# A change to a kernel

A Trainium2 kernel in raw Bass. Each change is traced through the code before it is run; then its result is given, and at the end why.

## The inputs

From the reference program:

~~~python
D_MODEL = 1024
BATCH = 1
SEQ = 128
DEPTH = 2
DEC_BATCH = 1
DEC_SEQ = 1024
PAST_LEN = 256
F32 = jnp.float32
GRID_W = 64
EPS = 1e-6
D_FF = 4 * D_MODEL
MIX_WIDTH = D_MODEL
N_EVEN = (DEPTH + 1) // 2
N_ODD = DEPTH // 2
N_DIR = 2
ATT_HEADS = 8
ATT_KV_HEADS = 2
HEAD_DIM = 64
ATT_WIDTH = ATT_HEADS * HEAD_DIM
ATT_KV_WIDTH = ATT_KV_HEADS * HEAD_DIM
ATT_GROUP = ATT_HEADS // ATT_KV_HEADS
ROPE_THETA = 10000.0
ROPE_PAIRS_PER_AXIS = HEAD_DIM // 4
Q_BLOCK = 128
MLSTM_HEADS = 4
MLSTM_HD = 128
MLSTM_WIDTH = MLSTM_HEADS * MLSTM_HD
MLSTM_CHUNK = 128
M_INIT = -1e30
LRU_WIDTH = 512
LRU_BLOCKS = 8
LRU_BD = LRU_WIDTH // LRU_BLOCKS
LRU_C = 8.0
CONV_W = 4
CONV_LEFT = 2
GLA_HEADS = 4
GLA_DK = 64
GLA_DV = 128
GLA_KW = GLA_HEADS * GLA_DK
GLA_WIDTH = GLA_HEADS * GLA_DV
GLA_RANK = 16
GLA_TAU = 16.0
GLA_CHUNK = 64
EVEN_SIZES = (ATT_WIDTH, ATT_KV_WIDTH, ATT_KV_WIDTH, MLSTM_WIDTH, MLSTM_WIDTH, MLSTM_WIDTH, MLSTM_WIDTH, N_DIR * MLSTM_HEADS, N_DIR * MLSTM_HEADS)
~~~

The reference program's inputs, by name, type and shape:

~~~text
x_prompt: float32 [1, 128, 1024]
x_sample: float32 [1, 1024, 1024]
cache_attn_k: float32 [1, 1, 2, 256, 64]
cache_attn_v: float32 [1, 1, 2, 256, 64]
state_mlstm_C: float32 [1, 1, 2, 4, 128, 128]
state_mlstm_n: float32 [1, 1, 2, 4, 128]
state_mlstm_m: float32 [1, 1, 2, 4]
state_lru_h: float32 [1, 1, 2, 512]
state_gla_S: float32 [1, 1, 2, 4, 64, 128]
c: float32 [1, 1024]
c_ctx: float32 [1024]
ada_w: float32 [2, 1024, 6144]
ada_b: float32 [2, 6144]
norm_mix_pre: float32 [2, 1024]
norm_mix_post: float32 [2, 1024]
norm_ffn_pre: float32 [2, 1024]
norm_ffn_post: float32 [2, 1024]
w_out: float32 [2, 1024, 1024]
ffn_w1: float32 [2, 1024, 4096]
ffn_w2: float32 [2, 4096, 1024]
w_in_even: float32 [1, 1024, 2832]
attn_q_norm: float32 [1, 64]
attn_k_norm: float32 [1, 64]
mlstm_i_bias: float32 [1, 2, 4]
mlstm_f_bias: float32 [1, 2, 4]
mlstm_norm: float32 [1, 512]
w_in_odd: float32 [1, 1024, 2592]
lru_conv_w: float32 [1, 4, 512]
lru_conv_b: float32 [1, 512]
lru_w_r: float32 [1, 2, 8, 64, 64]
lru_b_r: float32 [1, 2, 512]
lru_w_i: float32 [1, 2, 8, 64, 64]
lru_b_i: float32 [1, 2, 512]
lru_lambda: float32 [1, 2, 512]
gla_w_lr: float32 [1, 2, 16, 256]
gla_b_lr: float32 [1, 2, 256]
gla_norm: float32 [1, 512]
~~~

## The kernel

This version passes the check below. Parts that the changes do not touch are left out, as marked.

~~~python
from contextlib import ExitStack
import numpy as np
import concourse.bass as bass
from concourse import mybir
F32 = mybir.dt.float32
F32R = mybir.dt.float32r
ALU = mybir.AluOpType
ACT = mybir.ActivationFunctionType
AX = mybir.AxisListType
ds = bass.ds
P = 128
D = 1024
KD = D // P
SAMPLE_TILES, TILES = 8, 9
T = TILES * P
CTX = 8
# ... lines 17 to 22 left out
MH, MD = 4, 128
GH, GK, GV = 4, 64, 128
# ... lines 25 to 31 stand in the diff
NG = FF // FG
TB = 384
# ... lines 34 to 46 left out
    def link(self, ins):
        self.mark(ins)
        self.sync()
def trunk(nc, A):
    st = ExitStack()
    with st:
        slab = st.enter_context(nc.sbuf_tensor("slab", [P, 212800 // 4], F32))
        K = 1024
        SBUF0 = 16512
        CONST, AT0, WT0, RAW0, SCR0, END = 0, 14 * K, 86 * K, 154 * K, 170 * K, 170 * K + 38 * K - 230
        class Region:
            def __init__(self, start, end):
                self.at, self.end = start, end
            def __call__(self, name, shape, dt=F32):
                n = 4 * int(np.prod(shape[1:]))
                t = nc.alloc_sbuf_tensor_at(name, shape, dt, offset=SBUF0 + self.at)
                self.at += (n + 31) // 32 * 32
                assert self.at <= self.end, (name, self.at, self.end)
                return t
        sem = lambda name: st.enter_context(nc.semaphore(name))
        STAGE_SEMS = [36, 30, 15]
        stage_sets = [[sem(f"stage{b}_{n}") for n in range(STAGE_SEMS[b])] for b in range(3)]
        class Stage:
            def __init__(self, which, first=0):
                self.set = stage_sets[which][first:]
                self.names = {}
            def __call__(self, name):
                self.names[name] = self.set[len(self.names)]
                return self.names[name]
        psum = st.enter_context(nc.psum_tensor("psum", [P, 8, 512], F32))
# ... lines 77 to 88 left out
        gate_row_at = (const.at + 31) // 32 * 32
        gate_row = const("gate_row", [P, 2, D])
        relu_t = Region(gate_row_at, AT0)("relu_t", [P, 3, TB])
        AT = Region(AT0, WT0)("AT", [P, 2, KD, T], F32R)
# ... lines 93 to 98 left out
        ATf = AT[:].bitcast(F32)
# ... lines 100 to 102 left out
        sem_of = Stage(0)
# ... lines 104 to 119 left out
        def next_stage(eng, name, clear=()):
            barrier(eng, name)
            eng.drain()
            for which in clear:
                for s in stage_sets[which]:
                    nc.gpsimd.sem_clear(s)
# ... lines 126 to 145 left out
        COLUMNS = [(0, 512 * n) for n in range(4)] + [(1, 5120), (1, 5632)]
# ... lines 147 to 154 left out
        def col_load(sp, n):
            l, at = COLUMNS[n]
# ... lines 157 to 180 left out
        def col_keep(dve, n):
            l, at = COLUMNS[n]
# ... lines 183 to 190 left out
        def slot_source(q):
            l, at = (0, 2048 + 512 * q) if q < 8 else (1, 512 * (q - 8))
# ... lines 193 to 195 left out
        def ada_load(sp, q, h):
            l, at = slot_source(q)
# ... lines 198 to 214 left out
        def ada_products(pe, q):
# ... lines 216 to 218 left out
            for who in range(2):
                for m in range(4):
                    at = 256 + 2 * m + who
                    mm = nc.tensor.matmul(psum[:, 6 + s, at:at + 1], ada_acc[:, s, who, m * P:(m + 1) * P], ones[:, 0:1], start=True, stop=True)
            mm.then_inc(ada_sum[s], 1)
        def ada_keep(dve, q):
            l, at = slot_source(q)
# ... lines 226 to 254 left out
        def staged(eng, first, second, chain=None, per=0):
# ... lines 256 to 271 left out
        xs = [x_all, nc.dram_tensor("x_1", [TILES, P, D], F32, kind="Internal").ap(), nc.dram_tensor("x_2", [TILES, P, D], F32, kind="Internal").ap(),
              nc.dram_tensor("x_3", [TILES, P, D], F32, kind="Internal").ap(), A["y_all"]]
# ... lines 274 to 305 left out
        def norm_tensor(pe):
            B = norm_mix
# ... lines 308 to 338 left out
        def norm_scalar(act, chain):
            nc.scalar.preload_act_table_set("natural_log_exp_and_others")
            B = norm_mix
# ... lines 342 to 350 left out
            def keep(t):
                b, n = norm_unit(t)
                act.wait_ge(proj_sum[b], n + 1)
                if n:
                    act.wait_ge(proj_out[b], 16 * n)
                nc.scalar.activation(stage[b][:, :], psum[:, b, :], ACT.Copy).then_inc(proj_kept[b], 1)
# ... lines 357 to 371 left out
        def norm_vector(dve, chain):
            B = norm_mix
# ... lines 374 to 411 left out
        def gate_vector(dve, l, sub, diag=None, part=range(4)):
            diag = diag or (diag_mix, diag_ffn)[sub]
            for u in part:
                n = 4 * (2 * l + sub) + u
                if u >= 2:
                    dve.wait_ge(row_sum, n - 1)
                for k in range(4):
                    ins = nc.vector.tensor_scalar(diag[:, u % 2, k, :], ident[:, :], post_scale[:, l, sub, 4 * (u % 2) + k, u // 2:u // 2 + 1], None, ALU.mult)
                ins.then_inc(diag_ready, 1)
        def gate_tensor(pe, l, sub, diag=None, part=range(4), bank=6):
            diag = diag or (diag_mix, diag_ffn)[sub]
            for u in part:
                n = 4 * (2 * l + sub) + u
                pe.wait_ge(diag_ready, n + 1)
                if n >= 2:
                    pe.wait_ge(row_kept, n - 1)
                nc.tensor.matmul(psum[:, bank + u % 2, :], ones[:, :], diag[:, u % 2, :, :].rearrange("p k n -> p (k n)"), start=True, stop=True).then_inc(row_sum, 1)
        def gate_scalar(act, l, sub, part=range(4), bank=6):
            for u in part:
                n = 4 * (2 * l + sub) + u
                act.wait_ge(row_sum, n + 1)
                nc.scalar.activation(gate_row[:, u // 2, (u % 2) * 512:(u % 2 + 1) * 512], psum[:, bank + u % 2, :], ACT.Copy).then_inc(row_kept, 1)
        w_in = sem("w_in")
        w_high = sem("w_high")
        w_low = sem("w_low")
# ... lines 437 to 449 left out
        def load_group(sp, g):
            src, width = group_source(g)
            if g:
                sp.wait_ge(w_low, g)
            sp.dma_start(RAW[:, 0:KD * width].rearrange("p (k n) -> p k n", k=KD), src).then_inc(w_in, 16)
        def split_high(act, g, part=(0, 1)):
# ... lines 456 to 463 left out
        def split_low(pool, g, parts=1):
# ... lines 465 to 471 left out
            ins.then_inc(w_low, 1)
        proj_sum = [sem(f"proj_sum{s}") for s in range(3)]
        proj_kept = [sem(f"proj_kept{s}") for s in range(3)]
        proj_out = [sem(f"proj_out{s}") for s in range(3)]
        stage = [Region(at, end)(f"stage{n}", [P, 512]) for n, (at, end) in enumerate(
            ((WT0 + 64 * K, RAW0), (WT0 + 66 * K, RAW0), (gate_row_at + 8 * K, AT0)))]
        feat = [nc.dram_tensor("feat_even", [TILES, P, 2832], F32, kind="Internal").ap(),
# ... lines 479 to 485 stand in the diff
                return kind, 3, P
            return kind, max(1, width // P), min(P, width)
        def uses_before(l, c):
            return sum(group_shape(ll, cc)[1] for ll in range(LAYERS) for cc in range(N_GROUPS) if (ll, cc) < (l, c))
        def units(c, l=0):
            return 3 * group_shape(l, c)[1]
        def units_before(c):
            return sum(units(cc, 1) for cc in range(1, c))
# ... lines 494 to 510 left out
        def proj_unit(pe, l, c, i, s):
            kind, iters, feats = group_shape(l, c)
            g, width = 8 * l + c, GROUPS[l][c][1]
            for k in range(KD):
                for n, (a, b) in enumerate(PASSES):
                    first, last = k == 0 and n == 0, k == KD - 1 and n == 2
                    if kind == "T":
                        rows_ = slice(i * TB + s * P, i * TB + (s + 1) * P) if isinstance(i, int) else ds(i * TB + s * P, P)
                        mm = nc.tensor.matmul(psum[:, s, 0:width], AT[:, a, k, rows_], wt(g, b, width)[:, k, :], start=first, stop=last)
                    else:
                        cols_ = slice(i * P, i * P + feats) if isinstance(i, int) else ds(i * P, feats) if iters > 1 else slice(0, feats)
                        mm = nc.tensor.matmul(psum[0:feats, s, 0:TB], wt(g, a, width)[:, k, cols_], AT[:, b, k, s * TB:(s + 1) * TB], start=first, stop=last)
            mm.then_inc(proj_sum[s], 1)
        def proj_tensor(pe, l):
            for c in range(1, N_GROUPS):
                kind, iters, feats = group_shape(l, c)
                base = uses_before(l, c)
                pe.wait_ge(w_low, 8 * l + c + 1)
                for u in range(units(c, l)):
# ... lines 530 to 535 stand in the diff
                        continue
                    for q in products_at(c, u):
                        ada_products(pe, q)
# ... lines 539 to 544 stand in the diff
                if q:
                    ada_keep(dve, q - 1)
            ada_keep(dve, SLOTS - 1)
        def proj_scalar(act, chain, l):
            if l:
                lru_rate_scalar(act, chain)
            for c in range(1, N_GROUPS):
# ... lines 552 to 556 left out
                w = width if kind == "T" else TB
                def evacuate(i, s):
                    act.wait_ge(proj_sum[s], i + (base + 1))
                    act.wait_ge(proj_out[s], 16 * i + 16 * base)
                    nc.scalar.activation(stage[s][0:feats, 0:w], psum[0:feats, s, 0:w], ACT.Copy, scale=scale).then_inc(proj_kept[s], 1)
                for u in range(units(c, l)):
# ... lines 563 to 572 stand in the diff
                    sp.wait_ge(at_low[s], (5, 4)[s])
                for q, h in ((0, 0), (0, 1), (1, 0), (1, 1)):
                    ada_load(sp, q, h)
            for c in range(1, N_GROUPS):
                kind, iters, feats = group_shape(l, c)
                g, (c0, width, _), base = 8 * l + c, GROUPS[l][c], uses_before(l, c)
                if l == 0 and c + 2 < 6:
                    load_group(sp, g + 2)
                def out(i, s):
                    sp.wait_ge(proj_kept[s], i + (base + 1))
                    if kind == "T":
                        sp.dma_start(feat[l][ds(i * 3 + s, 1), :, c0:c0 + width].rearrange("a p n -> (a p) n"), stage[s][:, 0:width]).then_inc(proj_out[s], 16)
                    else:
                        sp.dma_start(featT[l][ds(i + FIRST_F[l][c], 1), 0:feats, s * TB:(s + 1) * TB].rearrange("a p n -> (a p) n"),
                                     stage[s][0:feats, 0:TB]).then_inc(proj_out[s], 16)
# ... lines 588 to 596 stand in the diff
                        for n in range(N_FIRST, N_FIRST + 2):
# ... lines 598 to 602 left out
            for s in range(3):
                sp.wait_ge(proj_out[s], 16 * uses_before(l, N_GROUPS))
# ... lines 605 to 712 left out
        def w_raw(g):
            at = 2048 * ((g + 1) % 2)
# ... lines 715 to 1111 left out
        def mlp_scalar(act, l):
            def keep(p, g, dst):
                act.wait_ge(f_done, step_nth(p, g))
                nc.scalar.activation(in_blocks(dst), both_banks(x_bank(g)), ACT.Copy).then_inc(x_kept, 1)
# ... lines 1116 to 1569 left out
        KEYS = PAST + SAMPLE_TILES * P
# ... lines 1571 to 1619 left out
        sem_of = Stage(1)
# ... lines 1621 to 1767 left out
        sem_of = Stage(0)
# ... lines 1769 to 1804 left out
        def mlqk_sync(sp):
            def chunk_load(v):
                s = v % 2
                for d in range(2):
                    tile = passing(v)[d]
                    if v >= 2:
                        sp.wait_ge(u_sum, nth(d, v - 2) + 1)
                    sp.dma_start(ml_k[s][d][:].rearrange("p h n -> p (h n)"), feat[0][tile, :, 1296:1808]).then_inc(ml_in[s][d], 16)
                    sp.dma_start(ml_q[s][d][:, :, :], featT[0][:, :, tile * P:(tile + 1) * P].rearrange("h p t -> p h t")).then_inc(ml_in[s][d], 16)
                    sp.dma_start(ml_wi[s][d][:].rearrange("p h n -> p (h n)"), wi_rows[d][tile:tile + 1, :].to_broadcast([P, 512])).then_inc(ml_in[s][d], 16)
                    sp.dma_start(ml_v[s][d][:, :, 0:MD], feat[0][tile, :, 1808:2320].rearrange("p (h n) -> p h n", h=4)).then_inc(ml_in[s][d], 16)
# ... lines 1816 to 2129 left out
        def att_tensor(pe):
# ... lines 2131 to 2155 left out
            def turned_scores(n, kt):
# ... lines 2157 to 2165 left out
                at = KEYS if t == CTX else kt * P
# ... lines 2167 to 2352 left out
        sem_of = Stage(1)
# ... lines 2354 to 2375 left out
        def out_sync(sp, l):
            B = norm_mix
# ... lines 2378 to 2403 left out
        def out_tensor(pe, l):
            B = norm_mix
# ... lines 2406 to 2464 left out
        def out_scalar(act, chain, l):
            B = norm_mix
# ... lines 2467 to 2563 left out
        def out_vector(dve, chain, l):
            B = norm_mix
# ... lines 2566 to 2640 left out
        LT = CX + P
# ... lines 2642 to 2648 stand in the diff
        l_g = l_xp[:, 2:LT + 2]
# ... lines 2650 to 2665 left out
        lru_out = nc.dram_tensor("lru_out", [4, P, T], F32, kind="Internal").ap()
        sem_of = Stage(0)
# ... lines 2668 to 2670 left out
        l_sum, l_gate, l_a_ready, l_sig, l_tanh, l_w_ready, l_sqrt = (sem_of(n) for n in ("l_sum", "l_gate", "l_a_ready", "l_sig", "l_tanh", "l_w_ready", "l_sqrt"))
        l_inner, l_gelu_tanh, l_gelu = (sem_of(n) for n in ("l_inner", "l_gelu_tanh", "l_gelu"))
# ... lines 2673 to 2680 stand in the diff
            sp.dma_start(l_conv[:, :, :], A["lru_conv"]).then_inc(l_const_in, 16)
            sp.dma_start(l_h0[:, :, :], A["lru_h0"]).then_inc(l_const_in, 16)
        def lru_x_load(sp, c):
# ... lines 2684 to 2687 left out
            if c >= 2:
                sp.wait_ge(l_gelu, c - 1)
            for u in (c, c + 4, c + 8):
                sp.wait_ge(proj_out[u % 3], 16 * (unit_nth(u) + 1))
            for part in range(2):
                tok_, pad = TOK[part], SPARE[part]
                sp.dma_start(l_xp[:, pad.start + 2:pad.stop + 2], featT[1][c][:, tok_]).then_inc(l_x_in, 16)
        def lru_mat_load(sp, c):
            if c:
                sp.wait_ge(l_sum, 4 * c)
            else:
                sp.wait_ge(l_clear, 1)
            sp.dma_start(l_mat[:, :, :], A["lru_mat"][c]).then_inc(l_mat_in, 16)
        def lru_gate_load(sp, c):
            sp.wait_ge(l_conv_ready, min(c + 2, 4))
            for s in range(3):
                sp.wait_ge(proj_out[s], 16 * (uses_before(1, 1) + c + 1))
            for part in range(2):
                tok_, pad = TOK[part], SPARE[part]
                sp.dma_start(l_g[:, pad], featT[1][c + 4][:, tok_]).then_inc(l_g_in, 16)
        def lru_store(sp, c):
            sp.wait_ge(l_out_ready, c + 1)
            for part in range(2):
# ... lines 2711 to 2726 stand in the diff
            sp.dma_start(A["new_h"], l_last[:, :, :]).then_inc(l_states_out, 16)
            sp.wait_ge(l_stored, 128)
            sp.wait_ge(l_states_out, 16)
        def lru_gate(pe, n, g):
            c, d = n // 2, n % 2
            pe.wait_ge(l_mat_in, 16 * (c + 1))
            pe.wait_ge(l_conv_ready, c + 1)
            if 2 * n + g:
                pe.wait_ge(l_gate, 2 * n + g)
            for b in range(3):
# ... lines 2737 to 2755 stand in the diff
                nc.scalar.activation(dst[:].rearrange("p (b n) -> p b n", b=3), psum[:, 3:6, 0:W3], ACT.Exp, scale=-1.0,
                                     bias=l_bias[:, c:c + 1, 2 * d + g]).then_inc(l_gate, 1)
                act.wait_ge(l_gate, 2 * n + g + 1)
            if k == 0:
                nc.scalar.preload_act_table_set("natural_log_exp_and_others")
# ... lines 2761 to 2771 left out
            elif k == 2:
                if n:
                    act.wait_ge(l_u, n)
# ... lines 2775 to 2789 left out
        def lru_vector(dve, chain):
# ... lines 2791 to 2814 left out
            def tile_out(c):
# ... lines 2816 to 2821 left out
                dve.wait_ge(l_gelu, c + 1)
# ... lines 2823 to 2836 left out
            for n in range(ROUNDS):
# ... lines 2838 to 2849 left out
                if d:
                    dve.wait_ge(l_gelu_tanh, c + 1)
                    nc.vector.scalar_tensor_tensor(l_t[:, :], l_t[:, :], 1.0, l_g, ALU.add, ALU.mult).then_inc(l_gelu, 1)
                dve.wait_ge(l_sqrt, n + 1)
                nc.vector.tensor_tensor(l_w[:, :], l_i[:, :], l_w[:, :], ALU.mult).then_inc(l_u, 1)
                dve.wait_ge(l_u, n + 1)
# ... lines 2856 to 2861 left out
        GT = P + 1
        glB = Region(SCR0, END)
# ... lines 2864 to 2981 stand in the diff
                nc.vector.tensor_scalar(mid[:, :, :], gate_sum[:, :, :, P // 2], sign / TAU, None, ALU.mult)
# ... lines 2983 to 2992 left out
        gl_S = glU("gl_S", [P, 4, 2 * P])
# ... lines 2994 to 2997 left out
        gt_decay = [both(f"gt_decay{s}", [P, 2], glU) for s in range(2)]
        gl_ring = [gl_E, both("gl_E_second", [P, 4, P], glU)]
        gt_W = [both("gt_W", [P, 4, P], glU), both("gt_W_odd", [P, 4, P], glW)]
        sem_of = Stage(0)
# ... lines 3002 to 3004 left out
            two(n) for n in ("wi_in", "wi_V", "wi_D", "wi_E", "wi_F", "wi_mm", "wi_put", "wi_o"))
# ... lines 3006 to 3012 stand in the diff
        T_BANK = 6
# ... lines 3014 to 3022 left out
        def chunk_load(sp, v):
            s = v % 2
            if v >= 2:
                sp.wait_ge(wi_o[s], v // 2)
            cols_ = slice(v * P, (v + 1) * P)
            for n, at in enumerate((10, 8, 10)):
                sp.dma_start(gl_kqk[s][:, 2 * n:2 * n + 2, :], featT[1][at:at + 2, :, cols_].rearrange("a p t -> p a t")).then_inc(wi_in[s], 16)
            sp.dma_start(gl_v[s][:, :], feat[1][v, :, 1536:2048]).then_inc(wi_in[s], 16)
        def backward_load(sp, v):
            tile = passing(v)[1]
            cols_ = slice(tile * P, (tile + 1) * P)
            if v:
                sp.wait_ge(gt_weighed[1], v)
            for n, at in enumerate((10, 8)):
                sp.dma_start(gt_kq[:, 2 * n:2 * n + 2, :], featT[1][at:at + 2, :, cols_].rearrange("a p t -> p a t")).then_inc(gt_in, 16)
            if v:
# ... lines 3039 to 3045 stand in the diff
                backward_load(sp, v)
                if v + 1 < TILES:
                    chunk_load(sp, v + 1)
            for d in range(2):
                sp.wait_ge(gt_S_new[d], TILES)
            for par in range(2):
                sp.dma_start(A["new_S"][par], gl_S[64 * par:64 * par + 64, :, par * P:(par + 1) * P]).then_inc(S_out, 16)
            sp.wait_ge(S_out, 32)
        def chunk_gpsimd(pool):
# ... lines 3055 to 3068 left out
            def copies(v):
                s = v % 2
                if v >= 2:
                    pool.wait_ge(wi_D[1], 3 * (v - 1))
# ... lines 3073 to 3079 stand in the diff
                for step in range(2, NL + 1):
                    B, p = LEVELS[step - 1], step % 2
                    H = B // 2
                    E, V = halves(exponents(v, step)[:, :, :], B), halves(gl_V[s][:, :, :], B)
# ... lines 3084 to 3093 left out
        def chunk_scalar(act):
# ... lines 3095 to 3114 left out
            def keep_o(v):
                act.wait_ge(wi_o[v % 2], v // 2 + 1)
                nc.scalar.activation(h_sum[:, :, v * P:(v + 1) * P], psum[:, O_BANK, :].rearrange("p (h n) -> p h n", h=4), ACT.Copy, scale=GK ** -0.5).then_inc(o_kept, 1)
            def widest(v):
                exponents_free(act, v, 1)
                E = exponents(v, 1)
                for q in range(4):
                    V = gate_sum[:, q, v, 1 - q // 2:GT - q // 2]
# ... lines 3123 to 3128 stand in the diff
                    if step == 1:
                        widest(v)
                    else:
                        act.wait_ge(wi_D[p], per_level(v, step) + 1 if p == 0 else 3 * v + (step - 1) // 2)
                        E = exponents(v, step)[:, :, :]
# ... lines 3134 to 3136 left out
                        state_exp(v, 0, 1)
                    if step == 4:
# ... lines 3139 to 3144 stand in the diff
                    if step == 7:
                        keep_kT(v)
        def chunk_vector(dve):
            def factors(v, step):
                s, B, p = v % 2, LEVELS[step - 1], step % 2
                H = B // 2
                F, E, G = halves(gl_F[p][:, :, :], B), halves(exponents(v, step)[:, :, :], B), halves(gl_kqk[s][:, :, :], B)
# ... lines 3152 to 3154 left out
                nc.vector.tensor_tensor(F[:, :, :, H:B], E[:, :, :, H:B], G[:, 2:6, :, H:B], ALU.mult).then_inc(wi_F[p], 1)
# ... lines 3156 to 3179 left out
                else:
                    nc.vector.tensor_scalar(hs, part, GK ** -0.5, None, ALU.mult).then_inc(gt_b_kept, 1)
# ... lines 3182 to 3187 stand in the diff
                    dve.wait_ge(wi_o[v % 2], v // 2 + 1)
                for ct in range(2):
                    for par in range(2):
                        r, c = slice(64 * par, 64 * par + 64), slice(par * P, (par + 1) * P)
                        S = gl_S[r, 2 * d + ct, c]
                        ins = nc.vector.scalar_tensor_tensor(S, S, gt_decay[v % 2][d][r, ct:ct + 1], psum[r, U_BANK[d], (2 * ct + par) * P:(2 * ct + par + 1) * P], ALU.mult, ALU.add)
# ... lines 3194 to 3199 left out
            def behind(v, step):
# ... lines 3201 to 3203 left out
                elif step == 5:
                    new_state(v, 0)
                    if v == SAMPLE_TILES - 1:
                        for d in range(2):
                            dve.wait_ge(gt_S_new[d], SAMPLE_TILES)
                        nc.vector.memset(gl_S[:, :, :], 0.0).then_inc(S_reset, 1)
                        dve.wait_ge(S_reset, 1)
                elif step == 6:
                    if not o_is_first(v):
                        add_o(v)
# ... lines 3214 to 3222 stand in the diff
                        factors(v, step + 2)
                    if step == 0 and v:
# ... lines 3225 to 3232 left out
        def chunk_tensor(pe):
            def level(v, step):
# ... lines 3235 to 3238 left out
                for ct in range(2):
                    for d, first in ((0, True), (1, False)) if step else ((0, True),):
                        for par in range(2):
# ... lines 3242 to 3246 left out
                            B = LEVELS[step - 1]
# ... lines 3248 to 3250 left out
                            F = gl_F[p][r, 2 * d + ct, :]
                            mm = nc.tensor.matmul(blocks(out)[:, :, cols], F, blocks(F)[:, :, cols], start=True, stop=True)
                mm.then_inc(wi_mm[p], 1)
            def turn_keys(v):
# ... lines 3255 to 3258 left out
                    for ct in range(2):
                        mm = nc.tensor.transpose(psum[:, T_BANK, (2 * d + ct) * P:(2 * d + ct + 1) * P], gt_W[v % 2][d][:, ct, :], ident[:, :])
# ... lines 3261 to 3266 stand in the diff
                    mm = nc.tensor.matmul(psum[:, bank, 2 * ct * P:2 * (ct + 1) * P], gt_W[v % 2][d][:, 2 + ct, :], gl_S[:, 2 * d + ct, :], start=(stop or ct == 0), stop=stop)
                return mm
# ... lines 3269 to 3284 left out
                    mm = nc.tensor.matmul(psum[:, O_BANK, h * P:(h + 1) * P], wsum[s][:, 2 * (h % 2) + h // 2, :], gl_v[s][:, h * P:(h + 1) * P], start=False, stop=(h == 3))
                mm.then_inc(wi_o[s], 1)
# ... lines 3287 to 3293 stand in the diff
                for step in range(2, NL + 1):
# ... lines 3295 to 3305 left out
        def mixer_sync(sp, l):
            if l == 0:
                gates_sync(sp)
                next_stage(sp, "mLSTM gates")
                mlqk_sync(sp)
                next_stage(sp, "mLSTM chunks and norms")
# ... lines 3312 to 3319 stand in the diff
            if l == 0:
                gates_gpsimd(pool)
                next_stage(pool, "mLSTM gates", clear=(1, 2))
                mlqk_gpsimd(pool)
                next_stage(pool, "mLSTM chunks and norms", clear=(0,))
# ... lines 3325 to 3332 stand in the diff
            if l == 0:
                gates_scalar(act, chain)
                next_stage(act, "mLSTM gates")
                mlqk_scalar(act, chain)
                next_stage(act, "mLSTM chunks and norms")
# ... lines 3338 to 3345 stand in the diff
            if l == 0:
                gates_tensor(pe)
                next_stage(pe, "mLSTM gates")
                mlqk_tensor(pe)
                next_stage(pe, "mLSTM chunks and norms")
# ... lines 3351 to 3358 stand in the diff
            if l == 0:
                gates_vector(dve, chain)
                next_stage(dve, "mLSTM gates")
                mlqk_vector(dve, chain)
                next_stage(dve, "mLSTM chunks and norms")
# ... lines 3364 to 3371 stand in the diff
        @block.sync
# ... lines 3373 to 3386 left out
        def _(pool):
# ... lines 3388 to 3390 left out
            for l in range(LAYERS):
                proj_gpsimd(pool, l)
                next_stage(pool, f"in-projection {l}", clear=(0,))
                mixer_gpsimd(pool, l)
# ... lines 3395 to 3401 stand in the diff
        @block.scalar
# ... lines 3403 to 3453 left out
def mixer_arrays(i, cols):
# ... lines 3455 to 3481 left out
    a["gla_w"], a["gla_b"] = np.tile(w, (4, 1, 1)), cols(i["gla_b_lr"][0]).reshape(P, 4)
# ... lines 3483 to 3489 left out
def column_order():
    sizes = [HEADS * HD, KV * HD, KV * HD, 512, 512, 512, 512, 8, 8]
    at = np.cumsum([0] + sizes)
    q = np.concatenate([np.arange(h * HD, (h + 1) * HD) for j in range(4) for h in (j, j + 4)])
    part = [np.arange(at[i], at[i + 1]) for i in range(9)]
# ... lines 3495 to 3526 left out
~~~

## The check

Each version is built for the chip and then run in the instruction-level simulator with its race detector on. The run must end, and the outputs must be finite and agree with the reference within bounds. A version can fail by a data race, a semaphore race, a deadlock, NaN or inf, wrong values, a read of memory that it has not written, or a refusal by the build. The simulator fills memory that was never written with NaN and refuses most reads of bytes that still belong to an earlier tile.

## Change 1, to the kernel above

~~~diff
--- before.py
+++ after.py
@@ -25,7 +25,7 @@
 RANK = 16
 LW = 512
 EVEN_GROUPS = [(0, 512, "T"), (512, 272, "T"), (784, 512, "F"), (1296, 512, "T"), (1808, 512, "T"), (2320, 512, "T")]
-ODD_GROUPS = [(0, 512, "F"), (512, 512, "F"), (1024, 512, "F"), (1536, 512, "T"), (2048, 512, "T"), (2560, 32, "F")]
+ODD_GROUPS = [(0, 512, "F"), (512, 512, "F"), (2560, 32, "F"), (1024, 512, "F"), (1536, 512, "T"), (2048, 512, "T")]
 GROUPS = [EVEN_GROUPS, ODD_GROUPS]
 N_GROUPS = 6
 FG = 256
@@ -479,7 +479,7 @@
                 nc.dram_tensor("feat_odd", [TILES, P, 2592], F32, kind="Internal").ap()]
         featT = [nc.dram_tensor("featT_even", [4, P, T], F32, kind="Internal").ap(),
                  nc.dram_tensor("featT_odd", [13, P, T], F32, kind="Internal").ap()]
-        FIRST_F = [{2: 0}, {0: 0, 1: 4, 2: 8, 5: 12}]
+        FIRST_F = [{2: 0}, {0: 0, 1: 4, 2: 12, 3: 8}]
         def group_shape(l, c):
             _, width, kind = GROUPS[l][c]
             if kind == "T":
@@ -530,6 +530,7 @@
                     i, s = u // 3, u % 3
                     if l:
                         lru_tensor(pe, units_before(c) + u)
+                        decay_tensor(pe, units_before(c) + u)
                     pe.wait_ge(proj_kept[s], i + base)
                     proj_unit(pe, l, c, i, s)
                     if l:
@@ -539,6 +540,7 @@
         def proj_vector(dve, chain, l):
             if l:
                 lru_vector(dve, chain)
+                decay_vector(dve, chain)
                 return
             for q in range(SLOTS):
                 ada_latent(dve, q)
@@ -563,10 +565,13 @@
                     evacuate(u // 3, u % 3)
                     if l:
                         lru_scalar(act, chain, units_before(c) + u)
+                        decay_scalar(act, chain, units_before(c) + u)
         def proj_gpsimd(pool, l):
             for c in range(1, N_GROUPS):
                 if (l, c) != (0, 5):
                     split_low(pool, 8 * l + c + 1, 4 if l else 1)
+            if l:
+                decay_gpsimd(pool)
         def proj_sync(sp, l):
             if l == 0:
                 for s in range(2):
@@ -588,9 +593,10 @@
                 for u in range(units(c, l)):
                     out(u // 3, u % 3)
                     if l:
-                        if u == 3 and c + 2 < 7:
+                        if u == min(3, units(c, l) - 1) and c + 2 < 7:
                             load_group(sp, g + 2)
                         lru_sync(sp, units_before(c) + u)
+                        decay_sync(sp, units_before(c) + u)
                         continue
                     if (c, u) == (5, 1):
                         sp.wait_ge(*group_done(4))
@@ -2642,7 +2648,8 @@
         W3 = LT // 3
         SPARE = [slice(0, NS), slice(CX, LT)]
         TOK = [slice(0, NS), slice(NS, T)]
-        LRU_FROM, LRU_EVERY, ROUNDS = 1, 5, 8
+        LRU_AT = [1, 5, 10, 14, 19, 23, 27, 31, 35]
+        ROUNDS = 8
         lruB = Region(SCR0, END)
         lruA = Region(gate_row_at, gate_row_at + 8 * K)
         l_xp = lruB("l_xp", [P, LT + 3])
@@ -2673,8 +2680,7 @@
         l_u, l_scanned, l_out_ready, l_stored, l_states, l_states_out = (sem_of(n) for n in ("l_u", "l_scanned", "l_out_ready", "l_stored", "l_states", "l_states_out"))
         GELU_A, GELU_B = 0.044715, float(np.sqrt(2.0 / np.pi))
         def lru_at(v):
-            n, k = (v - LRU_FROM) // LRU_EVERY, (v - LRU_FROM) % LRU_EVERY
-            return (n, k) if 0 <= n < ROUNDS else (None, None)
+            return [(n, v - LRU_AT[n]) for n in range(ROUNDS) if 0 <= v - LRU_AT[n] <= 4]
         def lru_const_sync(sp):
             sp.dma_start(l_bias[:, :, :], A["lru_bias"]).then_inc(l_const_in, 16)
             sp.dma_start(l_lam[:, :, :], A["lru_lam"]).then_inc(l_const_in, 16)
@@ -2711,16 +2717,16 @@
                 sp.dma_start(lru_out[c][:, TOK[part]], l_h[:, SPARE[part]]).then_inc(l_stored, 16)
         def lru_sync(sp, v):
             for c in range(4):
-                at = LRU_FROM + 2 * LRU_EVERY * c
-                if c == 1 and v == LRU_FROM + 1:
+                at, next_at = LRU_AT[2 * c + 1], LRU_AT[2 * c + 2]
+                if c == 1 and v == LRU_AT[0] + 1:
                     lru_x_load(sp, 1)
-                if v == at + LRU_EVERY + 1:
+                if v == at + 1:
                     lru_gate_load(sp, c)
-                if v == at + LRU_EVERY + 2 and c + 1 < 4:
+                if v == at + 2 and c + 1 < 4:
                     lru_mat_load(sp, c + 1)
-                if v == at + 2 * LRU_EVERY and c + 2 < 4:
+                if v == next_at and c + 2 < 4:
                     lru_x_load(sp, c + 2)
-                if v == at + 2 * LRU_EVERY + 2:
+                if v == next_at + 2:
                     lru_store(sp, c)
         def lru_end_sync(sp):
             sp.wait_ge(l_states, 4)
@@ -2737,19 +2743,19 @@
                 mm = nc.tensor.matmul(psum[:, 3 + b, 0:W3], l_mat[:, 2 * d + g, :], l_xc[c % 2][:, b * W3:(b + 1) * W3], start=True, stop=True)
             mm.then_inc(l_sum, 1)
         def lru_tensor(pe, v):
-            n, k = lru_at(v)
-            if k == 0:
-                lru_gate(pe, n, 0)
-            if k == 2:
-                lru_gate(pe, n, 1)
+            for n, k in lru_at(v):
+                if k == 0:
+                    lru_gate(pe, n, 0)
+                if k == 2:
+                    lru_gate(pe, n, 1)
         def lru_rate_scalar(act, chain):
             act.wait_ge(l_abs, 1)
             chain.link(nc.scalar.activation(l_rate[:, :, :], l_rate[:, :, :], ACT.Exp))
             nc.scalar.activation(l_rate[:, :, :], l_rate[:, :, :], ACT.Ln, bias=ones[:, 0:1]).then_inc(l_soft, 1)
         def lru_scalar(act, chain, v):
-            n, k = lru_at(v)
-            if n is None:
-                return
+            for n, k in lru_at(v):
+                lru_step_scalar(act, chain, n, k)
+        def lru_step_scalar(act, chain, n, k):
             c, d = n // 2, n % 2
             def exp_gate(dst, g):
                 act.wait_ge(l_sum, 2 * n + g + 1)
@@ -2864,118 +2870,120 @@
         gate_sum = glB("gate_sum", [P, 4, TILES, GT])
         gl_shared = glB.at
         gl_log = glB("gl_log", [P, 4, TILES, GT])
+        xc_at, i_at = SCR0 + 4640, SCR0 + 3 * 4640
+        gl_x = Region(xc_at, xc_at + 4640)("gl_x", [P, T])
+        gl_w = Region(SCR0, SCR0 + 2 * K)("gl_w", [P, 4, P])
+        gl_xp = Region(i_at, i_at + 4640)("gl_xp", [P, T], F32R)
+        mat_at = gate_row_at + 4640
+        gl_wp = Region(mat_at, mat_at + 2 * K)("gl_wp", [P, 4, P], F32R)
         glR = Region(RAW0, SCR0)
-        gl_x = glR("gl_x", [P, T])
-        gl_w = glR("gl_w", [P, 4, P])
-        gl_xp = glR("gl_xp", [P, T], F32R)
-        gl_wp = glR("gl_wp", [P, 4, P], F32R)
-        gl_b = glR("gl_b", [P, 4])
-        gl_keep = Region(WT0 + 56 * K, RAW0)("gl_keep", [P, TILES, GT])
+        gl_keep = glR("gl_keep", [P, TILES, GT])
+        gl_diag = glR("gl_diag", [P, 2, 4, P])
         glU = Region(WT0 + 32 * K, WT0 + 56 * K)
-        gate_end = glU("gate_end", [P, 4, TILES])
-        gate_mid = [glU(f"gate_mid{n}", [P, 4, TILES]) for n in range(2)]
-        sem_of = Stage(1)
-        gl_in = sem_of("gl_in")
-        gl_x_in = sem_of("gl_x_in")
+        bias_at = CONST + 2 * 512 + 768
+        glE = Region(bias_at, bias_at + 768)
+        gl_b = glE("gl_b", [P, 4])
+        gate_end = glE("gate_end", [P, 4, TILES])
+        gate_mid = [glE(f"gate_mid{n}", [P, 4, TILES]) for n in range(2)]
+        sem_of = Stage(2)
+        gl_in, gl_x_in = sem_of("gl_in"), sem_of("gl_x_in")
         gl_w_high, gl_w_low, gl_x_high, gl_x_low = (sem_of(n) for n in ("gl_w_high", "gl_w_low", "gl_x_high", "gl_x_low"))
-        gl_clear = sem_of("gl_clear")
-        gl_keep_ready = sem_of("gl_keep_ready")
-        gl_z = [sem_of(f"gl_z{n}") for n in range(2)]
-        gl_z_kept = [sem_of(f"gl_z_kept{n}") for n in range(2)]
-        gl_abs = sem_of("gl_abs")
-        gl_soft = sem_of("gl_soft")
-        gl_scanned = sem_of("gl_scanned")
+        gl_keep_ready, gl_z, gl_z_kept, gl_abs, gl_soft, gl_scanned = (
+            sem_of(n) for n in ("gl_keep_ready", "gl_z", "gl_z_kept", "gl_abs", "gl_soft", "gl_scanned"))
         lru_back = sem_of("lru_back")
+        gl_go = sem_of("gl_go")
+        X_AT, W_AT, PARTS_AT, Z_AT, ROWS_AT = 30, 35, 36, 38, 42
         QUADS = [slice(32 * n, 32 * n + 32) for n in range(4)]
-        def decay_sync(sp):
-            for rows_ in QUADS:
-                sp.dma_start(gl_x[rows_, :], featT[1][12, 0:32, :]).then_inc(gl_x_in, 16)
-            sp.dma_start(gl_w[:, :, :], A["gla_w"]).then_inc(gl_in, 16)
-            sp.dma_start(gl_b[:, :], A["gla_b"]).then_inc(gl_in, 16)
-            sp.wait_ge(gl_clear, 1)
-            chunk_load(sp, 0)
-            backward_load(sp, 0)
-            sp.wait_ge(S_clear, 1)
-            for par in range(2):
-                sp.dma_start(gl_S[64 * par:64 * par + 64, :, par * P:(par + 1) * P], A["gla_S"][par]).then_inc(S_in, 16)
-            for c in range(4):
-                sp.dma_start(ATf[:, 1, c, :], lru_out[c]).then_inc(lru_back, 16)
-            sp.wait_ge(lru_back, 64)
+        def decay_sync(sp, v):
+            if v == X_AT:
+                sp.dma_start(gl_b[:, :], A["gla_b"]).then_inc(gl_in, 16)
+                sp.wait_ge(l_u, 6)
+                for s in range(3):
+                    sp.wait_ge(proj_out[s], 16 * uses_before(1, 3))
+                for rows_ in QUADS:
+                    sp.dma_start(gl_x[rows_, :], featT[1][12, 0:32, :]).then_inc(gl_x_in, 16)
+            if v == W_AT:
+                sp.wait_ge(l_gelu, 4)
+                sp.dma_start(gl_w[:, :, :], A["gla_w"]).then_inc(gl_in, 16)
         def decay_gpsimd(pool):
-            nc.gpsimd.memset(gate_sum[:, :, :, 0:1], 0.0).then_inc(gl_clear, 1)
+            pool.wait_ge(w_low, 15)
             nc.gpsimd.memset(gl_keep[:, :, :], 1.0).then_inc(gl_keep_ready, 1)
-            nc.gpsimd.memset(gl_S[:, :, :], 0.0).then_inc(S_clear, 1)
             pool.wait_ge(gl_keep_ready, 1)
             nc.gpsimd.memset(gl_keep[:, :, 0:1], 0.0).then_inc(gl_keep_ready, 1)
-        def decay_tensor(pe):
-            gate_tensor(pe, 1, 0)
-            pe.wait_ge(gl_w_high, 1)
-            pe.wait_ge(gl_w_low, 2)
-            pe.wait_ge(gl_x_high, 1)
-            pe.wait_ge(gl_x_low, 1)
-            for n in range(4):
-                if n > 1:
-                    pe.wait_ge(gl_z_kept[n % 2], n // 2)
+        def decay_tensor(pe, v):
+            n = v - Z_AT
+            if n == 0:
+                pe.wait_ge(gl_w_high, 1)
+                pe.wait_ge(gl_w_low, 2)
+                pe.wait_ge(gl_x_high, 1)
+                pe.wait_ge(gl_x_low, 1)
+                pe.wait_ge(l_gate, 2 * ROUNDS)
+            if 0 <= n < 4:
+                pe.wait_ge(gl_z_kept, n)
                 for b in range(3):
-                    mm = nc.tensor.matmul(psum[:, 3 * (n % 2) + b, 0:TB], gl_wp[:, n, :], gl_xp[:, b * TB:(b + 1) * TB], start=True, stop=True)
-                mm.then_inc(gl_z[n % 2], 1)
+                    mm = nc.tensor.matmul(psum[:, 3 + b, 0:TB], gl_wp[:, n, :], gl_xp[:, b * TB:(b + 1) * TB], start=True, stop=True)
+                mm.then_inc(gl_z, 1)
+            if v in (ROWS_AT, ROWS_AT + 1):
+                part = v - ROWS_AT
+                gate_tensor(pe, 1, 0, gl_diag, part=range(2 * part, 2 * part + 2))
         flat_t = lambda a: a.rearrange("p t n -> p (t n)")
-        def decay_scalar(act, chain):
+        def decay_scalar(act, chain, v):
             def keep(n):
-                act.wait_ge(gl_z[n % 2], n // 2 + 1)
+                act.wait_ge(gl_z, n + 1)
                 nc.scalar.activation(gate_sum[:, n, :, :].rearrange("p (b t) n -> p b t n", b=3)[:, :, :, 1:GT],
-                                     psum[:, 3 * (n % 2):3 * (n % 2) + 3, 0:TB].rearrange("p b (t n) -> p b t n", t=3), ACT.Identity,
-                                     bias=gl_b[:, n:n + 1]).then_inc(gl_z_kept[n % 2], 1)
+                                     psum[:, 3:6, 0:TB].rearrange("p b (t n) -> p b t n", t=3), ACT.Identity,
+                                     bias=gl_b[:, n:n + 1]).then_inc(gl_z_kept, 1)
             def softplus(n):
                 act.wait_ge(gl_abs, n + 1)
-                log = flat_t(gl_log[:, n, :, :])
+                log = gl_log[:, n, :, 1:GT]
                 chain.link(nc.scalar.activation(log, log, ACT.Exp))
                 nc.scalar.activation(log, log, ACT.Ln, bias=ones[:, 0:1]).then_inc(gl_soft, 1)
-            nc.scalar.preload_act_table_set("natural_log_exp_and_others")
-            gate_scalar(act, 1, 0, [0])
-            act.wait_ge(gl_in, 32)
-            nc.scalar.activation(gl_wp[:, :, :], gl_w[:, :, :], ACT.Copy).then_inc(gl_w_high, 1)
-            gate_scalar(act, 1, 0, [1])
-            act.wait_ge(gl_x_in, 64)
-            nc.scalar.activation(gl_xp[:, :], gl_x[:, :], ACT.Copy).then_inc(gl_x_high, 1)
-            gate_scalar(act, 1, 0, [2, 3])
-            keep(0)
-            keep(1)
-            softplus(0)
-            keep(2)
-            softplus(1)
-            keep(3)
-            softplus(2)
-            softplus(3)
+            if v == PARTS_AT:
+                act.wait_ge(gl_x_in, 64)
+                act.wait_ge(l_u, ROUNDS)
+                nc.scalar.activation(gl_xp[:, :], gl_x[:, :], ACT.Copy).then_inc(gl_x_high, 1)
+                act.wait_ge(gl_in, 32)
+                act.wait_ge(l_sum, 2 * ROUNDS)
+                nc.scalar.activation(gl_wp[:, :, :], gl_w[:, :, :], ACT.Copy).then_inc(gl_w_high, 1)
+                nc.scalar.preload_act_table_set("natural_log_exp_and_others")
+            n = v - (Z_AT - 1)
+            if 0 <= n < 4:
+                keep(n)
+            if 0 <= n - 1 < 4:
+                softplus(n - 1)
+            if v in (ROWS_AT, ROWS_AT + 1):
+                part = v - ROWS_AT
+                gate_scalar(act, 1, 0, range(2 * part, 2 * part + 2))
         def decay_vector(dve, chain):
-            dve.wait_ge(gl_clear, 1)
             def magnitude(n):
-                dve.wait_ge(gl_z_kept[n % 2], n // 2 + 1)
-                z = flat_t(gate_sum[:, n, :, :])
-                nc.vector.scalar_tensor_tensor(flat_t(gl_log[:, n, :, :]), z, -1.0, z, ALU.mult, ALU.min).then_inc(gl_abs, 1)
+                dve.wait_ge(gl_z_kept, n + 1)
+                z = gate_sum[:, n, :, 1:GT]
+                nc.vector.scalar_tensor_tensor(gl_log[:, n, :, 1:GT], z, -1.0, z, ALU.mult, ALU.min).then_inc(gl_abs, 1)
             def sums(n):
-                log = flat_t(gl_log[:, n, :, :])
+                log = gl_log[:, n, :, 1:GT]
+                chain.link(nc.vector.memset(gl_log[:, n, :, 0:1], 0.0))
                 dve.wait_ge(gl_soft, n + 1)
-                chain.link(nc.vector.scalar_tensor_tensor(log, flat_t(gate_sum[:, n, :, :]), 0.0, log, ALU.min, ALU.subtract))
-                chain.link(nc.vector.memset(gl_log[:, n, :, 0:1], 0.0))
+                chain.link(nc.vector.scalar_tensor_tensor(log, gate_sum[:, n, :, 1:GT], 0.0, log, ALU.min, ALU.subtract))
                 dve.wait_ge(gl_keep_ready, 2)
-                nc.vector.tensor_tensor_scan(flat_t(gate_sum[:, n, :, :]), flat_t(gl_keep[:, :, :]), log, 0.0, ALU.mult, ALU.add).then_inc(gl_scanned, 1)
+                nc.vector.tensor_tensor_scan(flat_t(gate_sum[:, n, :, :]), flat_t(gl_keep[:, :, :]), flat_t(gl_log[:, n, :, :]), 0.0, ALU.mult, ALU.add).then_inc(gl_scanned, 1)
             gl_wpf, gl_xpf = gl_wp[:].bitcast(F32), gl_xp[:].bitcast(F32)
-            gate_vector(dve, 1, 0, part=[0, 1, 2])
+            dve.wait_ge(gl_x_high, 1)
+            nc.vector.tensor_tensor(gl_xp[64:128, :], gl_x[64:128, :], gl_xpf[64:128, :], ALU.subtract).then_inc(gl_x_low, 1)
             dve.wait_ge(gl_w_high, 1)
             for rows_ in (QUADS[1], QUADS[3]):
                 nc.vector.tensor_tensor(gl_wp[rows_, :, :], gl_w[rows_, :, :], gl_wpf[rows_, :, :], ALU.subtract).then_inc(gl_w_low, 1)
-            gate_vector(dve, 1, 0, part=[3])
-            dve.wait_ge(gl_x_high, 1)
-            nc.vector.tensor_tensor(gl_xp[64:128, :], gl_x[64:128, :], gl_xpf[64:128, :], ALU.subtract).then_inc(gl_x_low, 1)
             magnitude(0)
+            dve.wait_ge(w_low, 15)
+            gate_vector(dve, 1, 0, gl_diag, part=[0, 1])
             magnitude(1)
             sums(0)
             magnitude(2)
             sums(1)
+            dve.wait_ge(l_stored, 32 * 4)
             magnitude(3)
             sums(2)
             sums(3)
+            gate_vector(dve, 1, 0, gl_diag, part=[2, 3])
             dve.wait_ge(gl_scanned, 4)
             nc.vector.tensor_scalar(gate_end[:, :, :], gate_sum[:, :, :, P], 1.0 / TAU, None, ALU.mult)
             for mid, sign in zip(gate_mid, (1.0, -1.0)):
@@ -3006,7 +3014,7 @@
         o_kept = sem_of("o_kept")
         gt_exp, gt_weighed, gt_u, gt_S_new = (two(n) for n in ("gt_exp", "gt_weighed", "gt_u", "gt_S_new"))
         gt_in, gt_turned, gt_kT_kept, gt_b, gt_b_kept = (sem_of(n) for n in ("gt_in", "gt_turned", "gt_kT_kept", "gt_b", "gt_b_kept"))
-        S_clear, S_in, S_out, S_reset = (sem_of(n) for n in ("S_clear", "S_in", "S_out", "S_reset"))
+        S_in, S_out, S_reset = (sem_of(n) for n in ("S_in", "S_out", "S_reset"))
         lru_high = sem_of("lru_high")
         halves = lambda a, B: a.rearrange("p c (b n) -> p c b n", n=B)
         O_BANK, B_BANK, U_BANK = 4, 5, (7, 6)
@@ -3039,7 +3047,15 @@
                 sp.wait_ge(gt_u[1], v)
             sp.dma_start(gt_v[:, :], feat[1][tile, :, 1536:2048]).then_inc(gt_in, 16)
         def chunk_sync(sp):
+            sp.wait_ge(gl_go, 1)
+            chunk_load(sp, 0)
             sp.dma_start(level_mask[:, :, :], A["level_mask"]).then_inc(wi_mask_in, 16)
+            sp.wait_ge(gl_go, 2)
+            for par in range(2):
+                sp.dma_start(gl_S[64 * par:64 * par + 64, :, par * P:(par + 1) * P], A["gla_S"][par]).then_inc(S_in, 16)
+            backward_load(sp, 0)
+            for c in range(4):
+                sp.dma_start(ATf[:, 1, c, :], lru_out[c]).then_inc(lru_back, 16)
             chunk_load(sp, 1)
             out_ahead(sp, 1)
             for v in range(1, TILES):
@@ -3073,7 +3089,9 @@
                 for d in range(2):
                     nc.gpsimd.tensor_copy(gl_V[s][:, 2 * d:2 * d + 2, :], gate_sum[:, 2 * d:2 * d + 2, v, 1 - d:GT - d])
                 nc.gpsimd.tensor_copy(gl_I[s][:, :, :], gate_sum[:, :, v, 1:GT]).then_inc(wi_V[s], 1)
+            pool.drain().then_inc(gl_go, 1)
             copies(0)
+            nc.gpsimd.memset(gl_S[:, :, :], 0.0).then_inc(gl_go, 1)
             for v in range(TILES):
                 s, j = v % 2, v // 2
                 pool.wait_ge(wi_V[s], j + 1)
@@ -3123,6 +3141,7 @@
                     nc.scalar.activation(E[:, q, 0:P // 2], V[:, 0:P // 2], ACT.Exp, scale=-1.0 / TAU, bias=gate_mid[0][:, q, v:v + 1])
                     ins = nc.scalar.activation(E[:, q, P // 2:P], V[:, P // 2:P], ACT.Exp, scale=1.0 / TAU, bias=gate_mid[1][:, q, v:v + 1])
                 ins.then_inc(wi_E[1], 1)
+            act.wait_ge(gl_go, 1)
             for v in range(TILES):
                 for step in range(1, NL + 1):
                     p = step % 2
@@ -3139,6 +3158,7 @@
                         state_exp(v, 1, 0)
                         state_exp(v, 1, 1)
                     if step == 5 and v < 4:
+                        act.wait_ge(lru_back, 64)
                         nc.scalar.activation(AT[:, 0, v, :], ATf[:, 1, v, :], ACT.Copy).then_inc(lru_high, 1)
                     if step == 6 and v and o_is_first(v - 1):
                         keep_o(v - 1)
@@ -3182,6 +3202,8 @@
             def new_state(v, d):
                 dve.wait_ge(gt_u[d], v + 1)
                 dve.wait_ge(gt_exp[d], v + 1)
+                if v == 0:
+                    dve.wait_ge(S_in, 32)
                 if d:
                     dve.wait_ge(gt_b, v + 1)
                 else:
@@ -3214,9 +3236,9 @@
                     if v < 4:
                         dve.wait_ge(lru_high, v + 1)
                         nc.vector.tensor_tensor(AT[:, 1, v, :], ATf[:, 1, v, :], ATf[:, 0, v, :], ALU.subtract)
+            dve.wait_ge(gl_go, 1)
             first_factors(0)
             dve.wait_ge(wi_mask_in, 16)
-            dve.wait_ge(S_in, 32)
             for v in range(TILES):
                 for step in range(NL + 1):
                     if step + 2 <= NL:
@@ -3261,6 +3283,8 @@
                 mm.then_inc(gt_turned, 1)
             def from_state(v, d, bank, stop):
                 pe.wait_ge(gt_S_new[d], v)
+                if v == 0:
+                    pe.wait_ge(S_in, 32)
                 if v == CTX:
                     pe.wait_ge(S_reset, 1)
                 for ct in range(2):
@@ -3287,7 +3311,7 @@
             def begin(v):
                 pe.wait_ge(wi_in[v % 2], 64 * (v // 2) + 64)
                 level(v, 0)
-            pe.wait_ge(S_in, 32)
+            pe.wait_ge(gl_go, 1)
             begin(0)
             level(0, 1)
             for v in range(TILES):
@@ -3312,8 +3336,6 @@
                 att_sync(sp)
                 next_stage(sp, "attention")
             else:
-                decay_sync(sp)
-                next_stage(sp, "GLA decays")
                 chunk_sync(sp)
                 next_stage(sp, "GLA chunks")
         def mixer_gpsimd(pool, l):
@@ -3325,8 +3347,6 @@
                 att_gpsimd(pool)
                 next_stage(pool, "attention")
             else:
-                decay_gpsimd(pool)
-                next_stage(pool, "GLA decays", clear=(1,))
                 chunk_gpsimd(pool)
                 next_stage(pool, "GLA chunks", clear=(0,))
         def mixer_scalar(act, chain, l):
@@ -3338,8 +3358,6 @@
                 att_scalar(act, chain)
                 next_stage(act, "attention")
             else:
-                decay_scalar(act, chain)
-                next_stage(act, "GLA decays")
                 chunk_scalar(act)
                 next_stage(act, "GLA chunks")
         def mixer_tensor(pe, l):
@@ -3351,8 +3369,6 @@
                 att_tensor(pe)
                 next_stage(pe, "attention")
             else:
-                decay_tensor(pe)
-                next_stage(pe, "GLA decays")
                 chunk_tensor(pe)
                 next_stage(pe, "GLA chunks")
         def mixer_vector(dve, chain, l):
@@ -3364,8 +3380,6 @@
                 att_vector(dve)
                 next_stage(dve, "attention")
             else:
-                decay_vector(dve, chain)
-                next_stage(dve, "GLA decays")
                 chunk_vector(dve)
                 next_stage(dve, "GLA chunks")
         block = st.enter_context(nc.Block())
@@ -3395,7 +3409,7 @@
                 out_gpsimd(pool, l)
                 mlp_gpsimd(pool, l)
                 if l + 1 < LAYERS:
-                    next_stage(pool, f"mlp {l}", clear=(1,))
+                    next_stage(pool, f"mlp {l}", clear=(1, 2))
                     end_gpsimd(pool)
                 else:
                     barrier(pool, "end")
~~~

### Trace

**Step 1. The diff, hunk by hunk.**
- `ODD_GROUPS`, `FIRST_F`: the 32-wide group becomes c=2 and the rest shift.
- `proj_*`: `decay_tensor/vector/scalar/gpsimd/sync` now run inside in-projection 1. The group load triggers at `u == min(3, units-1)`.
- `LRU_AT`, `lru_at`, `lru_sync`, `lru_tensor`, `lru_scalar`: a table of starts, with adjacent rounds sharing a unit.
- Decay tiles: `gl_x`, `gl_w`, `gl_xp` go into the SCR0 area, `gl_wp` near `gate_row`, `gl_keep` and `gl_diag` into RAW, `gl_b`, `gate_end` and `gate_mid` into CONST. Semaphores come from Stage(2). z uses banks 3 to 5, and the gate rows use banks 6 and 7.
- Chunk stage: `gl_go`, later `S_in` and `lru_back` waits, and the "GLA decays" barrier removed.
- `clear=(1, 2)` after mlp 0.

**Step 2. Group order.** Units per group for c=1..5 are 12, 3, 12, 9, 9, so v runs 0–11, 12–14, 15–26, 27–35, 36–44. `FIRST_F` puts the 32-wide group in featT row 12 and c=3 in rows 8 to 11. `decay_sync` reads `featT[1][12, 0:32]`, and `chunk_load` reads rows 8 and 10. The T group at 1536 still feeds `feat[1][v, :, 1536:2048]`. These agree. `group_source` and the activation scale stand in left-out lines.

**Step 3. Does the short group starve the loader?** At c=2, u=2 (v=14), `load_group(12)` waits `w_low` 12, the split of group 11. That group was loaded at c=1, u=3. Group 13 follows at v=18 and group 14 at v=30. No wait here needs a later unit of sync itself.

**Step 4. LRU overlap.** Round 0 covers v=1..5 and round 1 v=5..9. At v=5 the scalar engine handles (0,4) and then (1,0). The tensor engine issues gate (1,0) after `l_gate` 2, which belongs to round 0. The middle round 4 takes 19..23 and the last 31..35. Gate loads come at 6, 15, 24, 32, next x loads at 10 and 19, stores at 12, 21, 29, 37. Offsets relative to the rounds match the old ones. The step bodies are partly left out, but no printed wait closes a cycle.

**Step 5. Stage(2) semaphores.** The count is 2+4+6+1+1 = 14 of 15. The clear after mlp 0 sits on gpsimd before its `split_low` increments of `w_low`. Sync reaches v=30 only through `load_group` waits on `w_low`, so the first use follows the clear.

**Step 6. Is clearing Stage 0 after in-projection racy against the chunk stage?** Gpsimd clears, then runs `pool.drain().then_inc(gl_go, 1)`. Sync, scalar, vector and tensor each wait `gl_go` 1 before any Stage 0 semaphore. The `gl_S` memset gives `gl_go` 2 before sync loads `gl_S`. Vector and tensor wait `S_in` 32 at v=0, and scalar waits `lru_back` 64. The removed waits for `S_clear`, `S_in` and `lru_back` are all replaced.

**Step 7. Handshake of the z products.** Scalar at v=37 runs `keep(0)`, waiting for `gl_z` 1. Tensor gives it at v=38 before its projection unit. That needs the parts from scalar v=36 and from vector, both earlier. For n=1, tensor at v=39 waits `gl_z_kept` 1, set at scalar v=37. For n=3, tensor at v=41 waits `gl_z_kept` 3. `softplus(1)` at v=39 needs `magnitude(1)`, behind `w_low` 15. Group 14 is loaded at v=30, though where its high split sits is left out. No deadlock is visible.

**Step 8. Overwrites before the products.** `gl_x` lands on an lru buffer after `l_u` 6, `gl_w` after `l_gelu` 4, `gl_xp` after `l_u` 8, `gl_wp` after `l_sum` 16. `gl_keep` (4672 rounded) plus `gl_diag` (4096) fit RAW's 16384 and wait for `w_low` 15. CONST's extra tiles need 32+160+320 = 512 of 768 bytes; what else lies there is left out.

**Step 9. Do the kept z values overwrite operands still needed?** `glB = Region(SCR0, END)` and its first tile is `gate_sum`, [P, 4, 9, 129], so one n takes 9·129·4 = 4644 bytes.
- n=0 covers 0..4644 from SCR0, over `gl_w` (0..2048) and the first 4 bytes of `gl_x`. Tensor waited `gl_w_low` 2 and `gl_x_low` 1, and `keep(0)` waits `gl_z` 1. Closed.
- n=1 covers 4644..9288, over the finished `gl_x`. Closed.
- n=2 covers 9288..13932. `gl_xp` starts at `i_at` = SCR0 + 3·4640 = 13920. The last 12 bytes overlap.

**Step 10. Following the 12 bytes.** `keep(2)` writes `gate_sum[:, 2, :, 1:GT]`. Elements t=8, n=126..128 are flat elements 1158..1160, at 9288 + 4632 = 13920 up to 13932. Those are `gl_xp[:, 0:3]`, tokens 0 to 2. `keep(2)` raises `gl_z_kept` to 3, and only then may product 3 start (`pe.wait_ge(gl_z_kept, n)`). Its first matmul reads `gl_xp[:, b * TB:(b + 1) * TB]` with b=0, overwritten columns included. Nothing rewrites `gl_xp`. The access is ordered, so this is not a race, and the bytes are finite. Unless the simulator refuses the read, `z` for n=3, tokens 0 to 2, is computed from logits of n=2 on every partition. The wrong log decays would then pass through `sums(3)` into `gate_sum` and the second direction's decays, and reach the output `y_all`. It happens on every schedule.

**Step 11. The same 4640 against 4644 mismatch in `gl_log`.** `gate_sum` rounds to 18592, so `gl_log[2]` ends at 18592 + 13932 = 32524, past an eighth 4640-byte lru slot's start at 32480. If `l_h` is that slot, `magnitude(2)` writes before `dve.wait_ge(l_stored, 32 * 4)` while the last store may still read it. The position of `l_h` is left out, so this stays a possibility.

**Step 12. Remaining places.** Column 0 of `gate_sum` loses its memset, but the flat scan writes it before the chunk copies read it. The gate-row halves that cover `gl_wp` (u=2,3 at v=43) follow all four products.

**Step 13. Weighing.** The certain fault is the overwrite of `gl_xp[:, 0:3]` before product 3. A store race in step 11 would be flagged sooner but rests on an unseen address. The doubt about the certain one, if the simulator lets the read pass, is size: three tokens of one gate tile, with log decays divided by 16. The run is expected to end with finite but wrong values.

Verdict before the run: it gives wrong values (chance of passing: 14 in 100).

### Result

The version failed with a data race.

~~~text
RaceCondition: Single-core race (core 0)
WRITE(gl_log_230) without proper synchronization with prior op READ(l_h_219) that updates stage0_24 to 112, but this WRITE only waited on stage0_24 >= 96 since its last clear or decrement (160 increments before that are not counted). The prior op is SDMA packets on HWDGE queue of SP (qSPDynamicHW) engines 0,1,2,3,4,5,6,7,8,9,10,11,12,13,14,15 (#499 on engine 0).
Prior Instruction I-1237 :  SP DMACopy wait:S[stage0_23]>=4 out=[dt.float32@lru_out_set+442368:[[1152, 128], [1, 1024]]] in=[dt.float32@l_h_219_set:[[1155, 128], [1, 1024]]] queue=qSPDynamicHW mode=Copy oob_is_err=True cce_op=AluOpType.bypass single_packet=False ant_dge_precooked=True  update:S[stage0_24]+=16
Current Instruction I-29105 : DVE TensorScalarPtr wait:S[stage2_8]>=3 out=[dt.float32@gl_log_230_set+2323:[[4644, 128], [129, 9], [1, 128]]] in=[dt.float32@gate_sum_229_set+2323:[[4644, 128], [129, 9], [1, 128]], -1, dt.float32@gate_sum_229_set+2323:[[4644, 128], [129, 9], [1, 128]]] op0=AluOpType.mult reverse0=False op1=AluOpType.min reverse1=False apply_transpose=False is_tensor_scalar_addr=False is_scalar_tensor_tensor=True is_tensor_tensor_scan=False negate_second_output=False  update:S[stage2_9]++1
~~~

## Trying a fix

Step 11's open case is this fault: `gl_log_230` from 2323 = 2·1161 + 1 is `magnitude(2)`; `stage0_24` is `l_stored`, whose 112 ends the racing `l_h_219` read, against 96 awaited. Step 10's `gl_xp` overlap needs mending too.

~~~diff
--- before.py
+++ after.py
@@ -2874,5 +2874,5 @@
         gl_x = Region(xc_at, xc_at + 4640)("gl_x", [P, T])
         gl_w = Region(SCR0, SCR0 + 2 * K)("gl_w", [P, 4, P])
-        gl_xp = Region(i_at, i_at + 4640)("gl_xp", [P, T], F32R)
+        gl_xp = Region(i_at + 32, i_at + 4640)("gl_xp", [P, T], F32R)
         mat_at = gate_row_at + 4640
         gl_wp = Region(mat_at, mat_at + 2 * K)("gl_wp", [P, 4, P], F32R)
@@ -2978,7 +2978,7 @@
             magnitude(1)
             sums(0)
+            dve.wait_ge(l_stored, 32 * 4)
             magnitude(2)
             sums(1)
-            dve.wait_ge(l_stored, 32 * 4)
             magnitude(3)
             sums(2)
~~~

The earlier `l_stored` wait puts all eight stores before `magnitude(2)`; sync issues the last at v=37 and needs nothing from that write, so no cycle appears. `gl_xp` now spans 13952 to 18560 from SCR0, past `gate_sum[2]`'s end at 13932, and its 4608 bytes exactly fill the slot's rest. Left-out addresses and the later chunk stage, which the failed run may never have reached, remain the main risk. Chance of passing: 80 in 100.

The patched version passed the check.

The pass confirms that waiting for `l_stored` 128 before `magnitude(2)` cures the race. `magnitude(2)` and `sums(1)` can no longer run beside the last store; the rest of the change stays. The `gl_xp` move passed only together with it, so neither hunk is proven alone, though the arithmetic calls for both. That nothing else writes the rest of its slot while `gl_xp` is in use rests on left-out lines. The patched version was not run on a chip.

## Why change 1 failed

The rule behind the message: a WRITE must be ordered after the prior READ of the same bytes has finished; here a wait for its semaphore, on the writing engine or through an engine that the writer has waited for, does that. Before the change, `sp.wait_ge(l_stored, 128)` in `lru_end_sync` and the "in-projection 1" barrier came ahead of any `gl_log` write, if `lru_end_sync`, whose call is left out, runs before that barrier. The change moved the decay work before the barrier, with a wait of its own for `l_stored` 128 only before `magnitude(3)`.

A chip could give wrong values: the Trainium skill (DMA: Bandwidth & Descriptors) says only the full semaphore count shows a DMA finished, so a late store could send decay magnitudes to `lru_out`.

The trace in hindsight. Step 11 had the pair and the arithmetic, then closed with "this stays a possibility". Step 13 then put the `gl_xp` overwrite first because the race "rests on an unseen address".

The printed wait before `magnitude(3)` hinted at the address. It points to `l_h` lying under the last quarter of `gl_log`, 32524..37168. If the slots keep the 4640-byte spacing of `xc_at` and `i_at`, the one that fits starts at 32480, below 32524. An unordered pair also stops the run when met, while values are compared at the end.

Steps 9 and 10 recount correctly: `gl_xp` lost 12 bytes to `keep(2)`. The patched version starts it beyond `keep(2)`'s end, so it lacks that fault. The overwrite alone was not run.

To carry over. When tiles of a different size are laid over older ones, compute each slice's byte range against each old tile's range. Order the first write that touches an old tile, even by a few bytes, after the last access to the bytes they share, a DMA's read included.
